# A change to a kernel

A Trainium2 kernel in Tile for eight cores. Each change is traced through the code before it is run; then its result is given, and at the end why.

## The inputs

From the reference program:

~~~python
D_MODEL = 1024
BATCH = 1
SEQ = 1024
DEPTH = 1
N_META = 16
DA_HEADS = 8
DA_HEAD_DIM = 64
DA_VDIM = 2 * DA_HEAD_DIM
DA_WIDTH = DA_HEADS * DA_VDIM
RET_HEADS = 4
RET_QK_DIM = D_MODEL // RET_HEADS
RET_V_DIM = 2 * D_MODEL // RET_HEADS
RET_WIDTH = RET_HEADS * RET_V_DIM
RET_CHUNK = 128
Q_BLOCK = 128
D_FF = 4 * D_MODEL
NORM_EPS = 1e-6
SPLITS = (
    DA_HEADS * 2 * DA_HEAD_DIM,
    DA_HEADS * 2 * DA_HEAD_DIM,
    DA_WIDTH,
    RET_HEADS * RET_QK_DIM,
    RET_HEADS * RET_QK_DIM,
    RET_WIDTH,
    RET_WIDTH,
    D_MODEL,
    D_MODEL,
)
D_IN = sum(SPLITS)
SPLIT_POINTS = tuple(int(c) for c in np.cumsum(SPLITS)[:-1])
kernel_name = "hybrid_diffattn_retention_gated_block"
_drawn_inputs = setup_float32
def setup_float32(seed: int = 0) -> dict:
    key = jax.random.key(0)
    ks = jax.random.split(key, 20)
    f = jnp.float32
    nrm = lambda k, shape, s: jax.random.normal(k, shape, f) * s
    return {
        "x": nrm(ks[0], (BATCH, SEQ, D_MODEL), 1.0),
        "meta_tokens": nrm(ks[1], (N_META, D_MODEL), 1.0),
        "norm_mix_g": 1.0 + nrm(ks[2], (DEPTH, D_MODEL), 0.02),
        "w_in": nrm(ks[3], (DEPTH, D_MODEL, D_IN), D_MODEL ** -0.5),
        "da_lambda_q1": nrm(ks[4], (DEPTH, DA_HEAD_DIM), 0.1),
        "da_lambda_k1": nrm(ks[5], (DEPTH, DA_HEAD_DIM), 0.1),
        "da_lambda_q2": nrm(ks[6], (DEPTH, DA_HEAD_DIM), 0.1),
        "da_lambda_k2": nrm(ks[7], (DEPTH, DA_HEAD_DIM), 0.1),
        "da_head_g": 1.0 + nrm(ks[8], (DEPTH, DA_VDIM), 0.02),
        "w_proj_da": nrm(ks[9], (DEPTH, DA_WIDTH, D_MODEL), DA_WIDTH ** -0.5),
        "w_proj_ret": nrm(ks[10], (DEPTH, RET_WIDTH, D_MODEL), RET_WIDTH ** -0.5),
        "w_out": nrm(ks[11], (DEPTH, D_MODEL, D_MODEL), D_MODEL ** -0.5),
        "norm_mlp_g": 1.0 + nrm(ks[12], (DEPTH, D_MODEL), 0.02),
        "w_up": nrm(ks[13], (DEPTH, D_MODEL, D_FF), D_MODEL ** -0.5),
        "w_down": nrm(ks[14], (DEPTH, D_FF, D_MODEL), D_FF ** -0.5),
        "final_norm_g": 1.0 + nrm(ks[15], (D_MODEL,), 0.02),
    }
def setup_float32(seed=0):
    import zlib
    import numpy as np
    out = dict(_drawn_inputs(seed))
    spreads = {}
    factors = {'norm_mix_g': 2.803,
     'da_lambda_k1': 4.238,
     'da_lambda_q2': 4.444,
     'da_head_g': 6.464,
     'norm_mlp_g': 3.403,
     'final_norm_g': 2.849}
    for name, (base, spread) in spreads.items():
        noise = np.random.default_rng([zlib.crc32(name.encode()), seed]).standard_normal(out[name].shape)
        drawn = base * np.exp(spread * noise) if base else spread * noise
        out[name] = __import__('jax').numpy.asarray(drawn.astype(out[name].dtype))
    for name, factor in factors.items():
        out[name] = (out[name] * factor).astype(out[name].dtype)
    return out
def setup_inputs():
    return {k: jnp.asarray(v).astype(jnp.bfloat16) for k, v in setup_float32(0).items()}
~~~

## The kernel

This version passes the check below.

~~~python
import numpy as np
import ml_dtypes
import concourse.bass as bass
from concourse import mybir
F32 = mybir.dt.float32
BF16 = mybir.dt.bfloat16
ACTF = mybir.ActivationFunctionType
ALU = mybir.AluOpType
AX = mybir.AxisListType
EPS = 1e-6
KB = 1024
P = 128
def input_shard_spec():
    return {}
def _tables():
    ident = np.eye(P, dtype=np.float32)
    q = np.arange(P)[:, None]
    k = np.arange(P)[None, :]
    maskneg = np.where(k <= q, 0.0, -1e30).astype(np.float32)
    mask01 = np.where(k >= q, 1.0, 0.0).astype(np.float32)
    ones = np.ones((P, P), np.float32)
    cmat = np.concatenate([ident, maskneg, mask01, ones], axis=1).astype(ml_dtypes.bfloat16)
    lg = np.log(1.0 - 2.0 ** (-5.0 - np.arange(4, dtype=np.float64)))
    core = np.zeros((8, P, 2), np.float32)
    alib = np.zeros((8, 2, 1040), np.float32)
    kpos = np.concatenate([np.arange(16, 1040), np.arange(16)])
    for c in range(8):
        core[c, :, 0] = lg[c // 2]
        core[c, :, 1] = -lg[c // 2]
        slope = 2.0 ** (-(c + 1.0))
        alib[c, 0] = slope * (kpos // 16) * 16
        alib[c, 1] = slope * (kpos % 16)
    return cmat, core, alib.astype(ml_dtypes.bfloat16)
def kernel(tc, ins, outs):
    nc = tc.nc
    out = outs[0]
    groups = [list(range(8))]
    cmat_np, core_np, alib_np = _tables()
    cmat_d = nc.inline_tensor(cmat_np, name="cmat")
    core_d = nc.inline_tensor(core_np, name="corec")
    alib_d = nc.inline_tensor(alib_np, name="alibc")
    x = ins["x"][0]
    w_in = ins["w_in"][0].rearrange("(ko p) c -> p ko c", p=P)
    with (
        tc.sbuf_pool(name="big", bufs=1) as big,
        tc.sbuf_pool(name="mid", bufs=1) as mid,
        tc.sbuf_pool(name="sb", bufs=1) as sb,
        tc.sbuf_pool(name="st", bufs=4) as st,
        tc.psum_pool(name="pmm", bufs=2) as pmm,
        tc.psum_pool(name="psc", bufs=2) as psc,
        tc.psum_pool(name="ptr", bufs=1) as ptr,
        tc.psum_pool(name="psm", bufs=1) as psm,
        tc.manual_schedule(engines={mybir.EngineType.SP, mybir.EngineType.PE, mybir.EngineType.Activation, mybir.EngineType.DVE}),
    ):
        def bt(name, shape, off_kb, dt=BF16):
            return big.tile(shape, dt, name=name, tag=name, offset=int(off_kb * KB))
        def mt(name, shape, off_b, dt=BF16):
            return mid.tile(shape, dt, name=name, tag=name, offset=off_b)
        pid = nc.sync.partition_id()
        xt = [bt(f"xt{rb}", [P, 1024], 16 + 2 * rb) for rb in range(9)]
        def load_x(rb):
            if rb < 8:
                nc.sync.dma_start(out=xt[rb][:], in_=x[rb * P:(rb + 1) * P, :])
            else:
                nc.sync.dma_start(out=xt[rb][:16], in_=ins["meta_tokens"][:, :])
        cm = sb.tile([P, 4 * P], BF16, name="cm")
        nc.sync.dma_start(out=cm[:], in_=cmat_d[:, :])
        ident, maskneg, mask01, ones = (cm[:, i * P:(i + 1) * P] for i in range(4))
        gmix = sb.tile([P, 8], BF16, name="gmix")
        load_x(0)
        nc.sync.dma_start(out=gmix[:], in_=ins["norm_mix_g"][0].rearrange("(ko p) -> p ko", p=P))
        wv = bt("wv", [P, 8, 384], 80)
        wqa = bt("wqa", [P, 8, 128], 86)
        wka = bt("wka", [P, 8, 128], 88)
        wqr = bt("wqr", [P, 8, 256], 90)
        wkr = bt("wkr", [P, 8, 256], 94)
        wgr = bt("wgr", [P, 8, 256], 98)
        pidx = pid
        nc.sync.dma_start(out=wv[:, :, 0:128], in_=w_in[:, :, bass.ds(pidx * 128 + 2048, 128)])
        nc.sync.dma_start(out=wv[:, :, 128:384], in_=w_in[:, :, bass.ds(pidx * 256 + 5120, 256)])
        for rb in range(1, 4):
            load_x(rb)
        nc.sync.dma_start(out=wqa[:], in_=w_in[:, :, bass.ds(pidx * 128, 128)])
        nc.sync.dma_start(out=wka[:], in_=w_in[:, :, bass.ds(pidx * 128 + 1024, 128)])
        load_x(8)
        for rb in range(4, 8):
            load_x(rb)
        cc = sb.tile([P, 2], F32, name="cc")
        nc.sync.dma_start(out=cc[:], in_=core_d[bass.ds(pidx, 1), :, :].rearrange("o p c -> (o p) c"))
        uT = [bt("uT0", [P, 8, 512], 102), bt("uT1", [P, 8, 512], 110)]
        uTm = bt("uTm", [P, 8, 16], 118)
        qa = [bt(f"qa{c}", [66, 1024], 118.5 + 2 * c) for c in range(2)]
        ka = [bt(f"ka{c}", [66, 1040], 122.5 + 2.5 * c) for c in range(2)]
        qr = bt("qr", [P, 2, 1024], 128)
        kr = bt("kr", [P, 2, 1040], 132)
        v = [bt(f"v{i}", [P, 384], 136.25 + 0.75 * i) for i in range(9)]
        for c in range(2):
            nc.sync.dma_start(out=ka[c][64:66, :], in_=alib_d[bass.ds(pidx, 1), :, :].rearrange("o a k -> (o a) k"))
            nc.gpsimd.memset(qa[c][64:66, :], 1.0)
        lmt = sb.tile([P, 4, 64], BF16, name="lmt")
        for i, n in enumerate(("da_lambda_q1", "da_lambda_k1", "da_lambda_q2", "da_lambda_k2")):
            nc.sync.dma_start(out=lmt[:, i, :], in_=ins[n][0:1, :].broadcast_to([P, 64]))
        hg = sb.tile([P, 1], BF16, name="hg")
        nc.sync.dma_start(out=hg[:], in_=ins["da_head_g"][0].rearrange("(p o) -> p o", o=1))
        nc.sync.dma_start(out=wqr[:], in_=w_in[:, :, bass.ds((pidx >> 1) * 256 + 3072, 256)])
        nc.sync.dma_start(out=wkr[:], in_=w_in[:, :, bass.ds((pidx >> 1) * 256 + 4096, 256)])
        nc.sync.dma_start(out=wgr[:], in_=w_in[:, :, bass.ds(pidx * 256 + 7168, 256)])
        pos = mt("pos", [P, 1040], 0, F32)
        nc.gpsimd.iota(pos[:, 0:1024], [[1, 1024]], base=0, channel_multiplier=0, allow_small_or_imprecise_dtypes=True)
        nc.gpsimd.iota(pos[:, 1024:1040], [[1, 16]], base=-16, channel_multiplier=0, allow_small_or_imprecise_dtypes=True)
        half = sb.tile([P, 8], F32, name="half")
        nc.vector.memset(half[:], -0.5)
        def rsqrt(dst, src, n, w):
            nc.gpsimd.tensor_tensor(dst, src, half[:n, 0:w], ALU.pow)
        op = {}
        xs = {}
        def norm(key, xin, n, tile):
            junk = sb.tile([P, 1024], BF16, name="junk", tag="junk", bufs=1)
            ss = st.tile([P, 1], F32, name="ss")
            nc.scalar.activation(junk[:n], xin[:n], ACTF.Square, scale=1.0 / 32.0, accum_out=ss[:n])
            rs = st.tile([P, 1], F32, name="rs")
            nc.gpsimd.tensor_scalar(ss[:n], ss[:n], EPS, None, ALU.add)
            rsqrt(rs[:n], ss[:n], n, 1)
            nc.vector.tensor_scalar(tile[:n], xin[:n], rs[:n], None, ALU.mult)
            xs[key] = tile
        def flip(key, n, dst, pool, tag):
            pt = pool.tile([P, 8, P], BF16, name="ptp", tag=tag)
            for ko in range(8):
                nc.tensor.transpose(pt[:, ko, :n], xs[key][:n, ko * P:(ko + 1) * P], ident[:n, :n])
            nc.vector.tensor_tensor(dst, pt[:, :, :n], gmix[:, :, None].broadcast_to([P, 8, n]), ALU.mult)
        def ucol(rb):
            return (lambda ko: uTm[:, ko, :]) if rb == 8 else (lambda ko: uT[rb // 4][:, ko, (rb % 4) * P:(rb % 4 + 1) * P])
        def vproj(rb):
            n = 16 if rb == 8 else P
            u = ucol(rb)
            ps = pmm.tile([P, 512], F32, name="ps", tag="mm")
            for ko in range(8):
                nc.tensor.matmul(ps[:n, 0:384], u(ko), wv[:, ko, :], start=ko == 0, stop=ko == 7)
            nc.scalar.activation(v[rb][:n], ps[:n, 0:384], ACTF.Copy)
        def qk_da(w, dst, sc, c):
            ps = pmm.tile([P, 512], F32, name="ps", tag="mm")
            for ko in range(8):
                nc.tensor.matmul(ps[:], w[:, ko, :], uT[c][:, ko, :], start=ko == 0, stop=ko == 7)
            for j in range(2):
                nc.scalar.activation(dst[j][0:64, c * 512:(c + 1) * 512], ps[64 * j:64 * j + 64, :], ACTF.Copy, scale=sc)
        def k_meta():
            ps = pmm.tile([P, 512], F32, name="ps", tag="mm")
            for ko in range(8):
                nc.tensor.matmul(ps[:, 0:16], wka[:, ko, :], uTm[:, ko, :], start=ko == 0, stop=ko == 7)
            for j in range(2):
                nc.scalar.activation(ka[j][0:64, 1024:1040], ps[64 * j:64 * j + 64, 0:16], ACTF.Copy)
        for rb in range(8):
            op[f"A{rb}"] = lambda rb=rb: norm(rb, xt[rb], P, bt(f"xs{rb % 2}", [P, 1024], 43 + 2 * (rb % 2)))
            op[f"B{rb}"] = lambda rb=rb: flip(rb, P, uT[rb // 4][:, :, (rb % 4) * P:(rb % 4 + 1) * P], *((psc, "sc") if rb < 4 else (ptr, "tr")))
        op["A8"] = lambda: norm(8, xt[8], 16, sb.tile([P, 1024], BF16, name="xs", tag="xs"))
        op["B8"] = lambda: flip(8, 16, uTm[:], ptr, "tr")
        for rb in range(9):
            op[f"V{rb}"] = lambda rb=rb: vproj(rb)
        for c in range(2):
            op[f"Q{c}"] = lambda c=c: qk_da(wqa, qa, 0.125, c)
            op[f"K{c}"] = lambda c=c: qk_da(wka, ka, 1.0, c)
        op["Km"] = k_meta
        tabs = {}
        def decay():
            tq = bt("tq", [P, 1024], 34, F32)
            tk = bt("tk", [P, 1040], 38, F32)
            nc.scalar.activation(tq[:], pos[:, 0:1024], ACTF.Exp, scale=cc[:, 0:1])
            nc.scalar.activation(tk[:], pos[:], ACTF.Exp, scale=cc[:, 1:2])
            tabs["q"], tabs["k"] = tq, tk
        op["T"] = decay
        wgt = [bt("wga", [P, 8, 1024], 48), bt("wgb", [P, 8, 1024], 64)]
        for g in range(2):
            nc.sync.dma_start(out=wgt[g][:], in_=w_in[:, :, 9216 + g * 1024:10240 + g * 1024])
        xo = sb.tile([P, 1024], BF16, name="xo")
        nc.sync.dma_start(out=xo[:], in_=x[bass.ds(pid * P, P), :])
        wpa = bt("wpa", [P, 8, 1024], 0)
        nc.sync.dma_start(out=wpa[:], in_=ins["w_proj_da"][0].rearrange("(ko p) c -> p ko c", p=P))
        wpr = [bt(f"wpr{g}", [P, 8, 1024], 16 + 16 * g) for g in range(2)]
        def load_wpr(g):
            nc.sync.dma_start(out=wpr[g][:], in_=ins["w_proj_ret"][0].rearrange("(ko p) c -> p ko c", p=P)[:, 8 * g:8 * g + 8, :])
        load_wpr(0)
        gmlp = sb.tile([P, 8], BF16, name="gmlp")
        nc.sync.dma_start(out=gmlp[:], in_=ins["norm_mlp_g"][0].rearrange("(ko p) -> p ko", p=P))
        fgb = sb.tile([P, 1024], BF16, name="fgb")
        nc.sync.dma_start(out=fgb[:], in_=ins["final_norm_g"].rearrange("(o c) -> o c", o=1).broadcast_to([P, 1024]))
        lpr = sb.tile([P, 2, 64], F32, name="lpr")
        nc.vector.tensor_tensor(lpr[:], lmt[:, 0:4:2, :], lmt[:, 1:4:2, :], ALU.mult)
        lsum = sb.tile([P, 2], F32, name="lsum")
        nc.vector.tensor_reduce(lsum[:], lpr[:], AX.X, ALU.add)
        lex = sb.tile([P, 2], F32, name="lex")
        nc.scalar.activation(lex[:], lsum[:], ACTF.Exp)
        nlam = sb.tile([P, 1], F32, name="nlam")
        nc.vector.scalar_tensor_tensor(nlam[:], lex[:, 1:2], -0.2, lex[:, 0:1], ALU.add, ALU.subtract)
        gs = sb.tile([P, 1], F32, name="gs")
        nc.vector.tensor_scalar(gs[:], hg[:], 0.8, None, ALU.mult)
        send_a = sb.tile([P, 8, P], BF16, name="send_a")
        recv_a = sb.tile([P, 8, P], BF16, name="recv_a")
        at = {}
        def scores(i):
            n = 128 * (i + 1)
            w = n + 16
            e = [mt(f"e{c}{i % 2}", [P, 1040], 2080 * (2 * c + i % 2)) for c in range(2)]
            s2 = st.tile([P, 2], F32, name="s2")
            for c in range(2):
                sc = psc.tile([P, 1024], F32, name="sc", tag="sc")
                q = qa[c][:, i * P:(i + 1) * P]
                hi = min(w, 1024)
                for a in range(0, hi, 512):
                    b = min(a + 512, n)
                    last = n <= a + 512
                    if b > a:
                        nc.tensor.matmul(sc[:, a:b], q, ka[c][:, a:b], start=True, stop=not last)
                    if last and a < n:
                        nc.tensor.matmul(sc[:, n - P:n], ident, maskneg, start=False, stop=True)
                    if n < 1024 and a <= n < a + 512:
                        nc.tensor.matmul(sc[:, n:w], q, ka[c][:, 1024:1040], start=True, stop=True)
                nm = st.tile([P, 2], F32, name="nm")
                nc.vector.tensor_reduce(nm[:, 0:1], sc[:, 0:hi], AX.X, ALU.max, negate=True)
                if n == 1024:
                    sm = psm.tile([P, 16], F32, name="sm", tag="sm")
                    nc.tensor.matmul(sm[:], q, ka[c][:, 1024:1040], start=True, stop=True)
                    nc.vector.tensor_reduce(nm[:, 1:2], sm[:], AX.X, ALU.max, negate=True)
                    nc.vector.tensor_tensor(nm[:, 0:1], nm[:, 0:1], nm[:, 1:2], ALU.min)
                    sp = st.tile([P, 2], F32, name="sp")
                    nc.scalar.activation(e[c][:, 0:1024], sc[:], ACTF.Exp, bias=nm[:, 0:1], accum_out=sp[:, 0:1])
                    nc.scalar.activation(e[c][:, 1024:1040], sm[:], ACTF.Exp, bias=nm[:, 0:1], accum_out=sp[:, 1:2])
                    nc.vector.tensor_tensor(s2[:, c:c + 1], sp[:, 0:1], sp[:, 1:2], ALU.add)
                else:
                    nc.scalar.activation(e[c][:, 0:w], sc[:, 0:w], ACTF.Exp, bias=nm[:, 0:1], accum_out=s2[:, c:c + 1])
            at[i] = [e, s2]
        def combine(i):
            e, s2 = at[i]
            w = 128 * (i + 1) + 16
            r2 = st.tile([P, 2], F32, name="r2")
            nc.vector.reciprocal(r2[:], s2[:])
            cf = st.tile([P, 1], F32, name="cf")
            nc.vector.scalar_tensor_tensor(cf[:], s2[:, 0:1], nlam[:], r2[:, 1:2], ALU.mult, ALU.mult)
            nc.vector.scalar_tensor_tensor(e[0][:, 0:w], e[1][:, 0:w], cf[:], e[0][:, 0:w], ALU.mult, ALU.add)
            at[i] = [e, r2]
        def a_flip(i):
            e, r2 = at[i]
            n = 128 * (i + 1)
            pt = ptr.tile([P, 8, P], BF16, name="pt", tag="tr")
            for j in range(i + 1):
                nc.tensor.transpose(pt[:, j, :], e[0][:, j * P:(j + 1) * P], ident)
            aT = mt(f"aT{i % 2}", [P, 9, P], 8320 + 2304 * (i % 2))
            nc.scalar.activation(aT[:, 0:i + 1, :], pt[:, 0:i + 1, :], ACTF.Copy)
            pm = psm.tile([16, P], BF16, name="pm", tag="sm")
            nc.tensor.transpose(pm[:], e[0][:, n:n + 16], ident)
            nc.vector.tensor_copy(aT[0:16, 8, :], pm[:])
            at[i] = [aT, r2]
        def a_out(i):
            aT, r2 = at[i]
            po = psm.tile([P, P], F32, name="po", tag="sm")
            for j in range(i + 1):
                nc.tensor.matmul(po[:], aT[:, j, :], v[j][:, 0:P], start=j == 0, stop=False)
            nc.tensor.matmul(po[:], aT[0:16, 8, :], v[8][0:16, 0:P], start=False, stop=True)
            jk = sb.tile([P, P], BF16, name="jk", tag="jk", bufs=2)
            so = st.tile([P, 1], F32, name="so")
            nc.scalar.activation(jk[:], po[:], ACTF.Square, scale=r2[:, 0:1], accum_out=so[:])
            ro = st.tile([P, 2], F32, name="ro")
            nc.gpsimd.tensor_scalar(ro[:, 0:1], so[:], 1.0 / 128.0, EPS, ALU.mult, ALU.add)
            rsqrt(ro[:, 1:2], ro[:, 0:1], P, 1)
            yb = sb.tile([P, P], BF16, name="yb", tag="yb", bufs=2)
            nc.vector.tensor_scalar(yb[:], po[:], ro[:, 1:2], r2[:, 0:1], ALU.mult, ALU.mult)
            at[i] = yb
        def a_send(i):
            py = psm.tile([P, P], BF16, name="py", tag="sm")
            nc.tensor.transpose(py[:], at[i][:], ident)
            nc.scalar.activation(send_a[:, i, :], py[:], ACTF.Copy, scale=gs[:])
        for i in range(8):
            for t, f in zip("smtoy", (scores, combine, a_flip, a_out, a_send)):
                op[f"{t}{i}"] = lambda i=i, f=f: f(i)
        sg = sb.tile([P, 2, 1024], BF16, name="sg", tag="sg")
        def ret_proj(w, dst, tab, c, d):
            ps = pmm.tile([P, 512], F32, name="ps", tag="mm")
            for ko in range(8):
                nc.tensor.matmul(ps[:], w[:, ko, d * P:(d + 1) * P], uT[c][:, ko, :], start=ko == 0, stop=ko == 7)
            nc.vector.tensor_tensor(dst[:, d, c * 512:(c + 1) * 512], ps[:], tabs[tab][:, c * 512:(c + 1) * 512], ALU.mult)
        def kr_meta():
            for d in range(2):
                ps = pmm.tile([P, 512], F32, name="ps", tag="mm")
                for ko in range(8):
                    nc.tensor.matmul(ps[:, 0:16], wkr[:, ko, d * P:(d + 1) * P], uTm[:, ko, :], start=ko == 0, stop=ko == 7)
                nc.vector.tensor_tensor(kr[:, d, 1024:1040], ps[:, 0:16], tabs["k"][:, 1024:1040], ALU.mult)
        def gr_proj(c, d):
            ps = pmm.tile([P, 512], F32, name="ps", tag="mm")
            for ko in range(8):
                nc.tensor.matmul(ps[:], wgr[:, ko, d * P:(d + 1) * P], uT[c][:, ko, :], start=ko == 0, stop=ko == 7)
            th = sb.tile([P, 512], F32, name="th", tag="th", bufs=2)
            nc.scalar.activation(th[:], ps[:], ACTF.Tanh, scale=0.5)
            nc.vector.scalar_tensor_tensor(sg[:, d, c * 512:(c + 1) * 512], th[:], 1.0, ps[:], ALU.add, ALU.mult)
        for c in range(2):
            for d in range(2):
                op[f"q{c}{d}"] = lambda c=c, d=d: ret_proj(wqr, qr, "q", c, d)
                op[f"k{c}{d}"] = lambda c=c, d=d: ret_proj(wkr, kr, "k", c, d)
                op[f"g{c}{d}"] = lambda c=c, d=d: gr_proj(c, d)
        op["km"] = kr_meta
        wup_d = ins["w_up"][0].rearrange("(ko p) c -> p ko c", p=P)
        wup = {}
        def load_up(g):
            wup[g] = bt(f"up{g}", [P, 8, 1024], 80 + 16 * g)
            nc.sync.dma_start(out=wup[g][:], in_=wup_d[:, :, g * 1024:(g + 1) * 1024])
        def a2a(send, recv):
            with tc.collective(replica_groups=groups, shared_outs=[recv[:]], sems=1) as cx:
                inc = cx.remote_dma_broadcast_einops(recv[:], send[:], remote_sem=cx.sems[0], rearrange="R P S F -> S P R F")
                cx.wait_inc(cx.sems[0], inc, acquire=[recv[:]])
        op["L"] = lambda: (load_wpr(1), load_up(0), load_up(1), load_up(2))
        op["CA"] = lambda: a2a(send_a, recv_a)
        send_r = sb.tile([P, 8, 258], BF16, name="send_r", tag="send_r")
        recv_r = sb.tile([P, 8, 258], BF16, name="recv_r")
        rt = {}
        units = [(c, kb) for c in range(2) for kb in [8] + list(range(4 * c + 4))]
        def ret_s(u):
            c, kb = units[u]
            if kb == 8:
                rt["o", c] = psc.tile([P, 2, 512], F32, name="po2", tag="sc")
            kp = 16 if kb == 8 else P
            c0 = 0 if kb == 8 else max(0, kb * P - c * 512)
            ps = pmm.tile([P, 512], F32, name="ps", tag="mm")
            for d in range(2):
                nc.tensor.matmul(ps[:kp, c0:512], kr[:, d, kb * P:kb * P + kp], qr[:, d, c * 512 + c0:(c + 1) * 512], start=d == 0, stop=d == 1)
            pT = mt(f"pT{u % 4}", [P, 512], 12928 + 1024 * (u % 4))
            f0 = c0
            if kb != 8 and kb >= 4 * c:
                nc.vector.scalar_tensor_tensor(pT[:, c0:c0 + P], ps[:, c0:c0 + P], 1.0 / 16.0, mask01, ALU.mult, ALU.mult)
                f0 = c0 + P
            if f0 < 512:
                if f0 == 0 and u % 2:
                    nc.vector.tensor_scalar(pT[:kp, f0:512], ps[:kp, f0:512], 1.0 / 16.0, None, ALU.mult)
                else:
                    nc.scalar.activation(pT[:kp, f0:512], ps[:kp, f0:512], ACTF.Copy, scale=1.0 / 16.0)
            rt[u] = pT, kp, c0
        def ret_o(u):
            c, kb = units[u]
            pT, kp, c0 = rt[u]
            for e_ in range(2):
                nc.tensor.matmul(rt["o", c][:, e_, c0:512], v[kb][:kp, P + e_ * P:2 * P + e_ * P], pT[:kp, c0:512], start=kb == 8, stop=kb == 4 * c + 3)
        def ret_y(c):
            po2 = rt["o", c]
            osq = sb.tile([P, 2, 512], BF16, name="osq", tag="mT")
            for a in range(2):
                b = 1 - a
                nc.scalar.activation(osq[:, a, :], po2[:, a, :], ACTF.Square)
                nc.vector.tensor_tensor(
                    send_r[:, 4 * c:4 * c + 4, b * P:(b + 1) * P],
                    po2[:, b, :].rearrange("p (s r) -> p s r", s=4),
                    sg[:, b, c * 512:(c + 1) * 512].rearrange("p (s r) -> p s r", s=4), ALU.mult)
            rt["q", c] = osq
        def ret_z(c):
            osq = rt["q", c]
            ps2 = psm.tile([P, 4], F32, name="ps2", tag="sm")
            for j in range(4):
                for e_ in range(2):
                    nc.tensor.matmul(ps2[:, j:j + 1], osq[:, e_, j * P:(j + 1) * P], ones[:, 0:1], start=e_ == 0, stop=e_ == 1)
            nc.vector.tensor_copy(send_r[:, 4 * c:4 * c + 4, 256], ps2[:, 0:4])
            nc.vector.tensor_tensor(send_r[:, 4 * c:4 * c + 4, 257], ps2[:, 0:4], send_r[:, 4 * c:4 * c + 4, 256], ALU.subtract)
        for u in range(len(units)):
            op[f"r{u}"] = lambda u=u: ret_s(u)
            op[f"w{u}"] = lambda u=u: ret_o(u)
        for c in range(2):
            op[f"Y{c}"] = lambda c=c: ret_y(c)
            op[f"Z{c}"] = lambda c=c: ret_z(c)
        op["CR"] = lambda: a2a(send_r, recv_r)
        uo = sb.tile([P, 8, P], BF16, name="uo", tag="uo")
        tg = {}
        def gate(g):
            tg[g] = mt(f"tg{g}", [P, 8, P], 8320 + 2304 * g)
            pg = psc.tile([P, 8, P], F32, name="pg", tag="sc")
            for cb in range(8):
                for ko in range(8):
                    nc.tensor.matmul(pg[:, cb, :], wgt[g][:, ko, cb * P:(cb + 1) * P], uo[:, ko, :], start=ko == 0, stop=ko == 7)
                if cb % 4 == 3:
                    hs = slice(cb - 3, cb + 1)
                    nc.scalar.activation(tg[g][:, hs, :], pg[:, hs, :], ACTF.Tanh, scale=0.5)
        op["XA"] = lambda: norm("o", xo, P, sb.tile([P, 1024], BF16, name="xs", tag="xs"))
        op["XB"] = lambda: flip("o", P, uo[:], ptr, "tr")
        op["G0"] = lambda: gate(0)
        op["G1"] = lambda: gate(1)
        plan = """
            A0 A1 B0 A2 B1 V0 A3 B2 V1 A8 B3 V2 A4 V3 T Q0 B8 K0 V8 Km
            A5 B4 s0 V4 A6 B5 m0 V5 t0 s1 A7 B6 o0 V6 m1 t1 y0 B7 s2 o1 V7 m2 t2 y1 s3 o2
            Q1 m3 t3 y2 K1 o3 s4 y3
            q00 m4 q01 t4 s5 k00 o4 k01 m5 y4 t5 s6 q10 o5 q11 km m6 y5 t6 s7 k10 o6 k11 m7 y6 t7 L
            g00 o7 g01 XA y7 CA g10 XB g11
            r0 r1 w0 r2 w1 r3 w2 r4 w3 r5 w4 Y0 r6 w5 r7 Z0 w6 r8 w7 r9 w8 r10 w9 r11 w10 r12 w11 r13 w12 w13 Y1
            G0 Z1 CR G1
        """
        for t in plan.split():
            op[t]()
        wo = bt("wo", [P, 8, 1024], 48)
        nc.sync.dma_start(out=wo[:], in_=ins["w_out"][0].rearrange("(ko p) c -> p ko c", p=P))
        load_up(3)
        wdn_d = ins["w_down"][0].rearrange("(ko p) c -> p ko c", p=P)
        wdn = [bt(f"dn{g}", [P, 8, 1024], o) for g, o in enumerate((64, 0, 16, 32))]
        for g in range(4):
            nc.sync.dma_start(out=wdn[g][:], in_=wdn_d[:, 8 * g:8 * g + 8, :])
        rr = st.tile([P, 8], F32, name="rr")
        nc.vector.tensor_reduce(rr[:, 0:4], recv_r[:, :, 256:258].rearrange("p (h s) c -> p h s c", s=2), AX.XY, ALU.add)
        nc.vector.tensor_scalar(rr[:, 0:4], rr[:, 0:4], 4.0 / 512.0, 4.0 * EPS, ALU.mult, ALU.add)
        rsqrt(rr[:, 4:8], rr[:, 0:4], P, 4)
        dg = sb.tile([P, 4, P], BF16, name="dg")
        for h in range(4):
            nc.vector.tensor_scalar(dg[:, h, :], ident, rr[:, 4 + h:5 + h], None, ALU.mult)
        prb = pmm.tile([P, 4, P], F32, name="prb", tag="mm")
        yr = sb.tile([P, 8, 2, P], BF16, name="yr", tag="sg")
        g1 = mt("g1", [P, 8, P], 12928, F32)
        pa = psc.tile([P, 8, P], F32, name="pa", tag="sc")
        for cb in range(8):
            for h in range(8):
                nc.tensor.matmul(pa[:, cb, :], wpa[:, h, cb * P:(cb + 1) * P], recv_a[:, h, :], start=h == 0, stop=h == 7)
            if cb == 3:
                nc.tensor.matmul(prb[:].rearrange("p a b -> p (a b)"), ones, dg[:].rearrange("p a b -> p (a b)"), start=True, stop=True)
                for h in range(4):
                    nc.vector.tensor_tensor(
                        yr[:, 2 * h:2 * h + 2, :, :].rearrange("p s e r -> p (s e) r"),
                        recv_r[:, 2 * h:2 * h + 2, 0:256].rearrange("p s (e r) -> p s e r", e=2),
                        prb[:, h, None, None, :].broadcast_to([P, 2, 2, P]), ALU.mult)
        for h in range(2):
            nc.vector.scalar_tensor_tensor(g1[:, 4 * h:4 * h + 4, :], tg[0][:, 4 * h:4 * h + 4, :], 1.0, pa[:, 4 * h:4 * h + 4, :], ALU.add, ALU.mult)
        mT = sb.tile([P, 8, P], BF16, name="mT", tag="mT")
        pr = psc.tile([P, 8, P], F32, name="pr", tag="sc")
        for cb in range(8):
            for k in range(16):
                nc.tensor.matmul(pr[:, cb, :], wpr[k // 8][:, k % 8, cb * P:(cb + 1) * P], yr[:, k // 2, k % 2, :], start=k == 0, stop=k == 15)
            if cb % 4 == 3:
                hs = slice(cb - 3, cb + 1)
                g2 = sb.tile([P, 4, P], F32, name="g2", tag="th", bufs=2)
                nc.vector.scalar_tensor_tensor(g2[:], tg[1][:, hs, :], 1.0, pr[:, hs, :], ALU.add, ALU.mult)
                nc.vector.tensor_tensor(mT[:, hs, :], g1[:, hs, :], g2[:], ALU.add)
        h2 = sb.tile([P, 1024], F32, name="h2", tag="send_r")
        hb = sb.tile([P, 1024], BF16, name="hb", tag="xs")
        u2 = sb.tile([P, 8, P], BF16, name="u2", tag="uo")
        hT = mt("hT", [P, 32, P], 0)
        ph = psc.tile([P, 2, 512], F32, name="ph", tag="sc")
        for kk in range(2):
            for n in range(2):
                cs = slice(n * 512, (n + 1) * 512)
                for k in range(4 * kk, 4 * kk + 4):
                    nc.tensor.matmul(ph[:, n, :], mT[:, k, :], wo[:, k, cs], start=k == 0, stop=k == 7)
                if kk:
                    nc.vector.scalar_tensor_tensor(hb[:, cs], ph[:, n, :], 0.5, xo[:, cs], ALU.mult, ALU.add)
        pu = [pmm.tile([P, 512], F32, name="ps", tag="mm") for _ in range(2)]
        def up(f, ps, kos):
            for j in range(4):
                fb = 4 * f + j
                for ko in kos:
                    nc.tensor.matmul(ps[:, j * P:(j + 1) * P], wup[fb // 8][:, ko, (fb % 8) * P:(fb % 8 + 1) * P], u2[:, ko, :], start=ko == 0 and j == 0, stop=ko == 7 and j == 3)
        def relu2(f, ps):
            rl = sb.tile([P, 512], F32, name="rl", tag="th", bufs=2)
            nc.scalar.activation(rl[:], ps[:], ACTF.Relu)
            nc.vector.tensor_tensor(hT[:, 4 * f:4 * f + 4, :].rearrange("p a r -> p (a r)"), rl[:], rl[:], ALU.mult)
        for n in range(2):
            pt = ptr.tile([P, 4, P], BF16, name="pt", tag="tr") if n == 0 else psm.tile([P, 4, P], BF16, name="pt1", tag="sm")
            hs = slice(4 * n, 4 * n + 4)
            if n:
                for f in range(2):
                    up(f, pu[f], range(4))
            for k in range(4):
                nc.tensor.transpose(pt[:, k, :], hb[:, (4 * n + k) * P:(4 * n + k + 1) * P], ident)
            nc.vector.tensor_tensor(u2[:, hs, :], pt[:], gmlp[:, hs, None].broadcast_to([P, 4, P]), ALU.mult)
        for n in range(2):
            cs = slice(n * 512, (n + 1) * 512)
            nc.vector.scalar_tensor_tensor(h2[:, cs], ph[:, n, :], 0.5, xo[:, cs], ALU.mult, ALU.add)
        for f in range(8):
            if f < 2:
                up(f, pu[f], range(4, 8))
                relu2(f, pu[f])
            else:
                ps = pmm.tile([P, 512], F32, name="ps", tag="mm")
                up(f, ps, range(8))
                relu2(f, ps)
        junk = sb.tile([P, 1024], BF16, name="junk", tag="junk", bufs=1)
        ss = st.tile([P, 1], F32, name="ss")
        nc.scalar.activation(junk[:], h2[:], ACTF.Square, scale=1.0 / 32.0, accum_out=ss[:])
        rs2 = sb.tile([P, 1], F32, name="rs2")
        nc.vector.tensor_scalar(rs2[:], ss[:], EPS, None, ALU.add)
        nc.vector.reciprocal(rs2[:], rs2[:])
        pd = psc.tile([P, 2, 512], F32, name="pd", tag="sc")
        y = sb.tile([P, 1024], F32, name="y", tag="sg")
        yf = sb.tile([P, 1024], F32, name="yf", tag="th2")
        ob = sb.tile([P, 1024], BF16, name="ob", tag="xs")
        s3 = st.tile([P, 2], F32, name="s3")
        for n in range(2):
            cs = slice(n * 512, (n + 1) * 512)
            for fb in range(32):
                nc.tensor.matmul(pd[:, n, :], hT[:, fb, :], wdn[fb // 8][:, fb % 8, cs], start=fb == 0, stop=fb == 31)
            nc.vector.scalar_tensor_tensor(y[:, cs], pd[:, n, :], rs2[:], h2[:, cs], ALU.mult, ALU.add)
            junk = sb.tile([P, 1024], BF16, name="junk", tag="junk", bufs=1)
            nc.scalar.activation(junk[:, cs], y[:, cs], ACTF.Square, scale=1.0 / 32.0, accum_out=s3[:, n:n + 1])
            nc.vector.tensor_tensor(yf[:, cs], y[:, cs], fgb[:, cs], ALU.mult)
        r3 = st.tile([P, 2], F32, name="r3")
        nc.gpsimd.tensor_tensor(r3[:, 0:1], s3[:, 0:1], s3[:, 1:2], ALU.add)
        nc.gpsimd.tensor_scalar(r3[:, 0:1], r3[:, 0:1], EPS, None, ALU.add)
        rsqrt(r3[:, 1:2], r3[:, 0:1], P, 1)
        nc.vector.tensor_scalar(ob[:, 0:640], yf[:, 0:640], r3[:, 1:2], None, ALU.mult)
        nc.scalar.activation(ob[:, 640:1024], yf[:, 640:1024], ACTF.Copy, scale=r3[:, 1:2])
        every = bt("every", [P, 8, 1024], 80)
        with tc.collective(replica_groups=groups, shared_outs=[every[:]], sems=1) as c3:
            inc = c3.remote_dma_broadcast_einops(every[:], ob[:], remote_sem=c3.sems[0], repeat="R P F -> S P R F")
            c3.wait_inc(c3.sems[0], inc, acquire=[every[:]])
        nc.sync.dma_start(out=out[0].rearrange("(r p) f -> p r f", p=P), in_=every[:])
~~~

## The check

Each version is built for the chip and then run in the instruction-level simulator with its race detector on. The run must end, and the outputs must be finite and agree with the reference within bounds. A version can fail by a data race, a semaphore race, a deadlock, NaN or inf, wrong values, a read of memory that it has not written, or a refusal by the build. The simulator fills memory that was never written with NaN and refuses most reads of bytes that still belong to an earlier tile. Tile gives a tile its slot at its first write; tiles of one tag take their slots in the order in which the code first writes them, while other ready work may be reordered; a deadlock over slots is found when the kernel is built.

## Change 1, to the kernel above

~~~diff
--- before.py
+++ after.py
@@ -68,6 +68,7 @@
         ident, maskneg, mask01, ones = (cm[:, i * P:(i + 1) * P] for i in range(4))
         gmix = sb.tile([P, 8], BF16, name="gmix")
         load_x(0)
+        load_x(1)
         nc.sync.dma_start(out=gmix[:], in_=ins["norm_mix_g"][0].rearrange("(ko p) -> p ko", p=P))
         wv = bt("wv", [P, 8, 384], 80)
         wqa = bt("wqa", [P, 8, 128], 86)
@@ -78,12 +79,12 @@
         pidx = pid
         nc.sync.dma_start(out=wv[:, :, 0:128], in_=w_in[:, :, bass.ds(pidx * 128 + 2048, 128)])
         nc.sync.dma_start(out=wv[:, :, 128:384], in_=w_in[:, :, bass.ds(pidx * 256 + 5120, 256)])
-        for rb in range(1, 4):
+        for rb in range(2, 6):
             load_x(rb)
         nc.sync.dma_start(out=wqa[:], in_=w_in[:, :, bass.ds(pidx * 128, 128)])
         nc.sync.dma_start(out=wka[:], in_=w_in[:, :, bass.ds(pidx * 128 + 1024, 128)])
         load_x(8)
-        for rb in range(4, 8):
+        for rb in range(6, 8):
             load_x(rb)
         cc = sb.tile([P, 2], F32, name="cc")
         nc.sync.dma_start(out=cc[:], in_=core_d[bass.ds(pidx, 1), :, :].rearrange("o p c -> (o p) c"))
@@ -114,15 +115,18 @@
             nc.gpsimd.tensor_tensor(dst, src, half[:n, 0:w], ALU.pow)
         op = {}
         xs = {}
-        def norm(key, xin, n, tile):
+        def rstd(dst, src, n, w):
+            nc.gpsimd.scalar_tensor_tensor(dst, src, EPS, half[:n, 0:w], ALU.add, ALU.pow)
+        def norm_sq(key, n):
             junk = sb.tile([P, 1024], BF16, name="junk", tag="junk", bufs=1)
             ss = st.tile([P, 1], F32, name="ss")
-            nc.scalar.activation(junk[:n], xin[:n], ACTF.Square, scale=1.0 / 32.0, accum_out=ss[:n])
+            nc.scalar.activation(junk[:n], xs[key][:n], ACTF.Square, scale=1.0 / 32.0, accum_out=ss[:n])
             rs = st.tile([P, 1], F32, name="rs")
-            nc.gpsimd.tensor_scalar(ss[:n], ss[:n], EPS, None, ALU.add)
-            rsqrt(rs[:n], ss[:n], n, 1)
-            nc.vector.tensor_scalar(tile[:n], xin[:n], rs[:n], None, ALU.mult)
-            xs[key] = tile
+            rstd(rs[:n], ss[:n], n, 1)
+            xs["r", key] = rs
+        def norm_mul(key, n, dst):
+            nc.vector.tensor_scalar(dst[:n], xs[key][:n], xs["r", key][:n], None, ALU.mult)
+            xs[key] = dst
         def flip(key, n, dst, pool, tag):
             pt = pool.tile([P, 8, P], BF16, name="ptp", tag=tag)
             for ko in range(8):
@@ -150,9 +154,13 @@
             for j in range(2):
                 nc.scalar.activation(ka[j][0:64, 1024:1040], ps[64 * j:64 * j + 64, 0:16], ACTF.Copy)
         for rb in range(8):
-            op[f"A{rb}"] = lambda rb=rb: norm(rb, xt[rb], P, bt(f"xs{rb % 2}", [P, 1024], 43 + 2 * (rb % 2)))
-            op[f"B{rb}"] = lambda rb=rb: flip(rb, P, uT[rb // 4][:, :, (rb % 4) * P:(rb % 4 + 1) * P], *((psc, "sc") if rb < 4 else (ptr, "tr")))
-        op["A8"] = lambda: norm(8, xt[8], 16, sb.tile([P, 1024], BF16, name="xs", tag="xs"))
+            xs[rb] = xt[rb]
+            op[f"A{rb}"] = lambda rb=rb: norm_sq(rb, P)
+            op[f"N{rb}"] = lambda rb=rb: norm_mul(rb, P, xt[rb])
+            op[f"B{rb}"] = lambda rb=rb: flip(rb, P, uT[rb // 4][:, :, (rb % 4) * P:(rb % 4 + 1) * P], psc, "sc")
+        xs[8] = xt[8]
+        op["A8"] = lambda: norm_sq(8, 16)
+        op["N8"] = lambda: norm_mul(8, 16, xt[8])
         op["B8"] = lambda: flip(8, 16, uTm[:], ptr, "tr")
         for rb in range(9):
             op[f"V{rb}"] = lambda rb=rb: vproj(rb)
@@ -183,16 +191,18 @@
         nc.sync.dma_start(out=gmlp[:], in_=ins["norm_mlp_g"][0].rearrange("(ko p) -> p ko", p=P))
         fgb = sb.tile([P, 1024], BF16, name="fgb")
         nc.sync.dma_start(out=fgb[:], in_=ins["final_norm_g"].rearrange("(o c) -> o c", o=1).broadcast_to([P, 1024]))
-        lpr = sb.tile([P, 2, 64], F32, name="lpr")
-        nc.vector.tensor_tensor(lpr[:], lmt[:, 0:4:2, :], lmt[:, 1:4:2, :], ALU.mult)
-        lsum = sb.tile([P, 2], F32, name="lsum")
-        nc.vector.tensor_reduce(lsum[:], lpr[:], AX.X, ALU.add)
-        lex = sb.tile([P, 2], F32, name="lex")
-        nc.scalar.activation(lex[:], lsum[:], ACTF.Exp)
         nlam = sb.tile([P, 1], F32, name="nlam")
-        nc.vector.scalar_tensor_tensor(nlam[:], lex[:, 1:2], -0.2, lex[:, 0:1], ALU.add, ALU.subtract)
         gs = sb.tile([P, 1], F32, name="gs")
-        nc.vector.tensor_scalar(gs[:], hg[:], 0.8, None, ALU.mult)
+        def lam_op():
+            lpr = sb.tile([P, 2, 64], F32, name="lpr")
+            nc.vector.tensor_tensor(lpr[:], lmt[:, 0:4:2, :], lmt[:, 1:4:2, :], ALU.mult)
+            lsum = sb.tile([P, 2], F32, name="lsum")
+            nc.vector.tensor_reduce(lsum[:], lpr[:], AX.X, ALU.add)
+            lex = sb.tile([P, 2], F32, name="lex")
+            nc.scalar.activation(lex[:], lsum[:], ACTF.Exp)
+            nc.vector.scalar_tensor_tensor(nlam[:], lex[:, 1:2], -0.2, lex[:, 0:1], ALU.add, ALU.subtract)
+            nc.vector.tensor_scalar(gs[:], hg[:], 0.8, None, ALU.mult)
+        op["LM"] = lam_op
         send_a = sb.tile([P, 8, P], BF16, name="send_a")
         recv_a = sb.tile([P, 8, P], BF16, name="recv_a")
         at = {}
@@ -231,8 +241,9 @@
         def combine(i):
             e, s2 = at[i]
             w = 128 * (i + 1) + 16
-            r2 = st.tile([P, 2], F32, name="r2")
-            nc.vector.reciprocal(r2[:], s2[:])
+            r2 = st.tile([P, 3], F32, name="r2")
+            nc.vector.reciprocal(r2[:, 0:2], s2[:])
+            nc.vector.tensor_scalar(r2[:, 2:3], r2[:, 0:1], 128.0 ** -0.5, None, ALU.mult)
             cf = st.tile([P, 1], F32, name="cf")
             nc.vector.scalar_tensor_tensor(cf[:], s2[:, 0:1], nlam[:], r2[:, 1:2], ALU.mult, ALU.mult)
             nc.vector.scalar_tensor_tensor(e[0][:, 0:w], e[1][:, 0:w], cf[:], e[0][:, 0:w], ALU.mult, ALU.add)
@@ -257,10 +268,9 @@
             nc.tensor.matmul(po[:], aT[0:16, 8, :], v[8][0:16, 0:P], start=False, stop=True)
             jk = sb.tile([P, P], BF16, name="jk", tag="jk", bufs=2)
             so = st.tile([P, 1], F32, name="so")
-            nc.scalar.activation(jk[:], po[:], ACTF.Square, scale=r2[:, 0:1], accum_out=so[:])
+            nc.scalar.activation(jk[:], po[:], ACTF.Square, scale=r2[:, 2:3], accum_out=so[:])
             ro = st.tile([P, 2], F32, name="ro")
-            nc.gpsimd.tensor_scalar(ro[:, 0:1], so[:], 1.0 / 128.0, EPS, ALU.mult, ALU.add)
-            rsqrt(ro[:, 1:2], ro[:, 0:1], P, 1)
+            rstd(ro[:, 1:2], so[:], P, 1)
             yb = sb.tile([P, P], BF16, name="yb", tag="yb", bufs=2)
             nc.vector.tensor_scalar(yb[:], po[:], ro[:, 1:2], r2[:, 0:1], ALU.mult, ALU.mult)
             at[i] = yb
@@ -373,16 +383,16 @@
                 if cb % 4 == 3:
                     hs = slice(cb - 3, cb + 1)
                     nc.scalar.activation(tg[g][:, hs, :], pg[:, hs, :], ACTF.Tanh, scale=0.5)
-        op["XA"] = lambda: norm("o", xo, P, sb.tile([P, 1024], BF16, name="xs", tag="xs"))
+        xs["o"] = xo
+        op["XA"] = lambda: norm_sq("o", P)
+        op["XN"] = lambda: norm_mul("o", P, sb.tile([P, 1024], BF16, name="xs", tag="xs"))
         op["XB"] = lambda: flip("o", P, uo[:], ptr, "tr")
         op["G0"] = lambda: gate(0)
         op["G1"] = lambda: gate(1)
         plan = """
-            A0 A1 B0 A2 B1 V0 A3 B2 V1 A8 B3 V2 A4 V3 T Q0 B8 K0 V8 Km
-            A5 B4 s0 V4 A6 B5 m0 V5 t0 s1 A7 B6 o0 V6 m1 t1 y0 B7 s2 o1 V7 m2 t2 y1 s3 o2
-            Q1 m3 t3 y2 K1 o3 s4 y3
-            q00 m4 q01 t4 s5 k00 o4 k01 m5 y4 t5 s6 q10 o5 q11 km m6 y5 t6 s7 k10 o6 k11 m7 y6 t7 L
-            g00 o7 g01 XA y7 CA g10 XB g11
+            A0 A1 N0 B0 N1 A2 B1 A3 V0 N2 B2 V1 N3 A4 B3 V2 A8 N4 A5 V3 B4 N8 N5 A6 Q0 B5 N6 A7 K0 B8 B6 N7 V8 LM Km B7
+            s0 V4 m0 s1 V5 t0 m1 o0 s2 V6 y0 t1 m2 V7 o1 s3 Q1 y1 t2 m3 K1 T o2 q00 s4 y2 t3 k00 m4 o3 q01 s5 y3 t4 k01 m5 o4 q10 s6
+            y4 t5 k10 m6 o5 q11 s7 y5 t6 k11 XA m7 o6 km g00 XN y6 t7 g01 o7 XB g10 y7 CA g11 L
             r0 r1 w0 r2 w1 r3 w2 r4 w3 r5 w4 Y0 r6 w5 r7 Z0 w6 r8 w7 r9 w8 r10 w9 r11 w10 r12 w11 r13 w12 w13 Y1
             G0 Z1 CR G1
         """
@@ -491,8 +501,7 @@
             nc.vector.tensor_tensor(yf[:, cs], y[:, cs], fgb[:, cs], ALU.mult)
         r3 = st.tile([P, 2], F32, name="r3")
         nc.gpsimd.tensor_tensor(r3[:, 0:1], s3[:, 0:1], s3[:, 1:2], ALU.add)
-        nc.gpsimd.tensor_scalar(r3[:, 0:1], r3[:, 0:1], EPS, None, ALU.add)
-        rsqrt(r3[:, 1:2], r3[:, 0:1], P, 1)
+        rstd(r3[:, 1:2], r3[:, 0:1], P, 1)
         nc.vector.tensor_scalar(ob[:, 0:640], yf[:, 0:640], r3[:, 1:2], None, ALU.mult)
         nc.scalar.activation(ob[:, 640:1024], yf[:, 640:1024], ACTF.Copy, scale=r3[:, 1:2])
         every = bt("every", [P, 8, 1024], 80)
~~~

### Trace

1. Hunks, in order.
 - Loads: `load_x(1)` moves up, and the groups become 2 to 5 and 6 to 7.
 - `norm` splits into `norm_sq` (Act plus a Pool `rstd`) and `norm_mul` (DVE); tags `ss`, `rs`, `junk`.
 - `xs[rb] = xt[rb]`, with N written in place. The `xs0`/`xs1` tiles at 43 and 45 KiB go away. B4 to B7 take tag `sc` in `psc`.
 - `lam_op` becomes op `LM`.
 - `r2` grows to [P, 3]; column 2 scales the Square in `a_out`.
 - XA is split into XA and XN.
 - The plan is rewritten: `T` moves after K1, and `L` after g11.
 - The last norm uses `rstd`.

2. Loads. Is any x block dropped or loaded twice? The order is 0, 1, then 2 to 5, then 8, then 6 and 7: nine blocks, each once. `range(2, 6)` and `range(6, 8)` close it.

3. Split norm. `rs` crosses from A to N through `xs["r", key]`. First trips: A0, A1, N0, so two live. Middle: A4, A8, N4, A5, N8, N5, so at most two live. End: A7 then N7, then XA and XN alone. The pool `st` has 4 slots per tag, so no wait forms there.

4. In-place scale. `nc.vector.tensor_scalar(dst[:n], xs[key][:n], ...)` with dst the same `xt[rb]` reads and writes identical elements. The 2-port overlap hazard that the Trainium skill describes for VectorE concerns a partial overlap, an output shifted against its input. Here the shift is zero, and the result is the normalized block that `flip` reads. For key 8 only rows 0 to 15 are touched, which are the rows the DMA wrote.

5. `rstd`. `nc.gpsimd.scalar_tensor_tensor(dst, src, EPS, half[:n, 0:w], ALU.add, ALU.pow)` gives (src + EPS)^(-0.5). All operands are SBUF, so the PSUM restriction on GpSimd is respected. Whether the builder accepts this instruction on that engine is not decided by the printed lines; the kernel before the change issues `tensor_tensor` and `tensor_scalar` there, and `pow` is already used. The shapes [n, 1] agree. This stays an open but modest risk of refusal.

6. `flip` for B4 to B7 in `psc`. The tile [P, 8, P] bf16 is 2 KiB per partition, within the 4 KiB `sc` slot. PSUM totals stay at 2 + 4 + 1 + 1 = 8 banks. B7 is planned before s0, and its DVE read frees the slot for the score tiles.

7. `LM`. Is `nlam` read before it is written? The plan has `LM Km B7` and then `s0 V4 m0`, so `combine(0)` follows. `gs` is first read by y0, later still. `lmt` and `hg` are loaded ahead of the big weight loads. Ordering holds.

8. `r2`. `reciprocal(r2[:, 0:2], s2[:])` and then column 2 = r2·128^-0.5. Squaring gives r2²·po²/128, and `rstd` adds EPS. The earlier form was r2²·po²/128 + EPS, so the values match.

9. Score buffers. `e{c}{i % 2}` is rewritten by s(i+2), so t(i) must precede it. First: `t0 m1 o0 s2`. Middle: `t2 m3 K1 T o2 q00 s4`. Last: t5 before s7. `aT{i % 2}` needs o(i) before t(i+2): o0 before t2 and o5 before t7. These hold among themselves.

10. What else lies at the `e` offsets? `e = [mt(f"e{c}{i % 2}", [P, 1040], 2080 * (2 * c + i % 2)) for c in range(2)]`: for i = 0, c = 0 the bytes are 0 to 2080 of `mid`; for i = 1, c = 0 they are 2080 to 4160. `pos = mt("pos", [P, 1040], 0, F32)` takes 1040 × 4 = 4160 bytes from offset 0. So `pos` covers exactly `e00` and `e01`.

11. When is `pos` finished with? Its readers are only in `decay`: `activation(tq[:], pos[:, 0:1024], ...)` and `activation(tk[:], pos[:], ...)`, op `T`. In the old plan `V3 T Q0` came before s0. In the new plan the second line reads `s0 V4 m0 s1 ... s3 Q1 y1 t2 m3 K1 T o2`. The readers of `pos` now come after the first writes of `e00` (s0) and `e01` (s1).

12. Could `e00` simply be written early? Tile gives `e00` its bytes at its first write, once the overlapping tile is released, and a release depends on all accessors, later-traced ones included. The kernel already rests on this: `load_wpr(0)` is traced before the A ops that read `xt`, at the same 16 to 32 KiB, and it must wait for those reads. So s0's `activation(e[c][:, 0:w], ...)` waits for `pos` to be released by T.

13. Could T run ahead to break the wait? `tc.manual_schedule` names `EngineType.Activation`, and both the s0 Exp and T's Exps are `nc.scalar.activation`. The order on Act is therefore that of the plan, s0 first, and the Trainium skill describes ScalarE's queue as strict FIFO. The s0 Exp needs T's reads; T's Exps stand behind the s0 Exp. That is a closed cycle on one engine, with no dependence on timing.

14. Is there a copy of `pos` elsewhere, or a changed offset? The diff leaves its `mt` line and both `iota` lines alone, so the overlap stands.

15. Other moved places. T still precedes q00 and k00, so `tabs` exists. Q1 and K1 precede s4. V8 precedes o0, and V7 precedes o7. `L` after g11 comes once `wgr`, `uT`, `qa` and `ka` have had their last uses, and nothing before it needs `wup`. `tq`/`tk` at 34 to 42.06 KiB lie clear of `xt[8]`, which ends at 34. On SP, `load_wpr(0)` waits for B7, with every load B7 needs queued before it.

16. Weighing. The cycle from steps 10 to 13 is certain on every schedule that keeps the Activation order, and it would be found at slot assignment. The refusal possibility in step 5 is unsettled and less likely. A premature overwrite of `pos` would need the early release that step 12 rules out. The forecast is a deadlock: s0 waits for the bytes of `pos`, while the ops that free them are queued behind it.

Verdict before the run: it deadlocks (chance of passing: 4 in 100).

### Result

The version was refused by the build.

~~~text
ValueError: I-220: Engine Pool is invalid for TensorScalarPtr instruction. Must be DVE. A scalar_tensor_tensor runs only on the Vector engine (DVE), and the compiler refuses the program. Use nc.vector.scalar_tensor_tensor
~~~

## Trying a fix

The message refuses a `scalar_tensor_tensor` on engine Pool. The change's new `rstd` issues `nc.gpsimd.scalar_tensor_tensor`, and step 5 left its acceptance open. Its callers are `norm_sq`, `a_out` and the last norm; every other printed `scalar_tensor_tensor` is on `nc.vector`. The repair must supply (src + EPS)^(-0.5). The add and `rsqrt`, both forms Pool accepted before, do so inside `rstd` and mend all callers, without relying on `pow` on DVE. Behind the refusal stands the cycle of steps 10 to 13: s0 writes `e00` over `pos`, yet T, its reader, follows on Activation. Placing `pos` at 43 KiB of `big`, where the change removed `xs0` and `xs1`, cuts it and keeps the new plan: 4160 bytes end at 47.0625 KiB, and only `wpr1`, loaded by L after T, overlaps.

~~~diff
--- before.py
+++ after.py
@@ -107,5 +107,5 @@
         nc.sync.dma_start(out=wkr[:], in_=w_in[:, :, bass.ds((pidx >> 1) * 256 + 4096, 256)])
         nc.sync.dma_start(out=wgr[:], in_=w_in[:, :, bass.ds(pidx * 256 + 7168, 256)])
-        pos = mt("pos", [P, 1040], 0, F32)
+        pos = bt("pos", [P, 1040], 43, F32)
         nc.gpsimd.iota(pos[:, 0:1024], [[1, 1024]], base=0, channel_multiplier=0, allow_small_or_imprecise_dtypes=True)
         nc.gpsimd.iota(pos[:, 1024:1040], [[1, 16]], base=-16, channel_multiplier=0, allow_small_or_imprecise_dtypes=True)
@@ -117,5 +117,6 @@
         xs = {}
         def rstd(dst, src, n, w):
-            nc.gpsimd.scalar_tensor_tensor(dst, src, EPS, half[:n, 0:w], ALU.add, ALU.pow)
+            nc.gpsimd.tensor_scalar(src, src, EPS, None, ALU.add)
+            rsqrt(dst, src, n, w)
         def norm_sq(key, n):
             junk = sb.tile([P, 1024], BF16, name="junk", tag="junk", bufs=1)
~~~

Both Pool instructions in `rstd` have forms that the passing kernel used. The add overwrites `ss`, `so` or `r3[:, 0:1]`, none of which is read again for its old value. `pos` now lies above `tk`, which ends at 42.0625 KiB, and below `wga` at 48, so s0 and s1 need nothing from T, and neither pool grows. `wpr1` waits only for T and the last table readers, all before L. The remaining risk is another fault hidden by the refusal in the rewritten plan. Chance of passing: 83 in 100.

The patched version passed the check.

The run confirms that the build takes the two Pool instructions; the patched version was not run on a chip. The patch cures the refusal and gives up only the fused instruction. The move of `pos` was not tried alone, so its need is unproven. "only `wpr1`" is false: `dn3`, at 32 KiB, also covers `pos`, harmlessly later. "waits only for T and the last table readers" is false: `wpr1` also waits for `xt[8]`.

## Why change 1 failed

The rule that decides the case comes from the build's message: the fused form exists on the Vector engine alone. Engine and instruction kind are refused, whatever the operands, the arithmetic or the schedule. Before the change the same sum and power were two separate Pool instructions, and each call of the fused form was on `nc.vector`, which protected these lines.

On a chip. The build refuses this version, so no program exists and nothing reaches a chip.

The trace in hindsight. Step 5 reached the right line but left it as "an open but modest risk of refusal". It noted that Pool issues `tensor_tensor` and `tensor_scalar` before the change, and did not add that every other printed `scalar_tensor_tensor` is on `nc.vector`. That was a warning, though the rule itself stands only in the message. Step 16 then ranked the refusal as "less likely" than the deadlock, although a refusal is equally independent of the schedule and the build can end on it first.

The deadlock of steps 10 to 13 was never run by itself. Its arithmetic and order hold against the code, and overlapping tiles placed by offset keep their first writes in program order, each waiting for the last use of the earlier tile. The message neither confirms nor denies it. The kernel before the change has `T` ahead of s0; the patched version leaves `T` after s0 but takes `pos` off the bytes of `e00` and `e01`, so neither has that cycle.

To carry over. When a change issues a `scalar_tensor_tensor`, check that this instruction exists on the engine named, not only that its operands and ALU operations are legal there: the build takes it on the Vector engine alone.
